# FFN up-projection: three pairs started early, in-place row combinations, and re-homed SBUF and PSUM tiles

A Trainium2 kernel in Tile, reviewed for correctness before it was run.

## The reference

~~~python
import jax, jax.numpy as jnp
from jax import lax
import numpy as np
D_MODEL = 1024
BATCH = 1
SEQ = 1024
DEPTH = 1
N_MEM = 256
EPS = 1e-6
MIX_WIDTH = D_MODEL
ATTN_WIDTH = MIX_WIDTH // 2
ATTN_HEAD_DIM = 64
ATTN_Q_HEADS = ATTN_WIDTH // ATTN_HEAD_DIM
ATTN_KV_HEADS = ATTN_Q_HEADS // 4
ATTN_KV_WIDTH = ATTN_KV_HEADS * ATTN_HEAD_DIM
WINDOW = 128
BLOCK = 128
HGRN_WIDTH = MIX_WIDTH - ATTN_WIDTH
HGRN_VAL_DIM = 128
HGRN_HEADS = HGRN_WIDTH // HGRN_VAL_DIM
HGRN_KEY_DIM = 128
HGRN_FDIM = HGRN_HEADS * HGRN_KEY_DIM
CHUNK = 64
IN_SPLITS = (ATTN_WIDTH, ATTN_KV_WIDTH, ATTN_KV_WIDTH, HGRN_FDIM, HGRN_FDIM, HGRN_WIDTH, HGRN_WIDTH)
IN_PROJ_WIDTH = sum(IN_SPLITS)
CA_HEADS = 4
CA_HEAD_DIM = D_MODEL // CA_HEADS
CA_WIDTH = CA_HEADS * CA_HEAD_DIM
D_FF = 2816
CONV_WIDTH = 3
kernel_name = "hybrid_swa_sink_hgrn2_memxattn_convffn"
def rms_norm(x, w):
    xf = x.astype(jnp.float32)
    y = xf * lax.rsqrt(jnp.mean(xf * xf, axis=-1, keepdims=True) + EPS)
    return (y * w.astype(jnp.float32)).astype(x.dtype)
def sliding_window_sink_attention(q, k, v, sinks):
    B, T, Hq, D = q.shape
    Hkv = k.shape[2]
    G = Hq // Hkv
    nb = T // BLOCK
    qb = q.reshape(B, nb, BLOCK, Hkv, G, D)
    def with_prev(t):
        tb = t.reshape(B, nb, BLOCK, Hkv, D)
        prev = jnp.pad(tb, ((0, 0), (1, 0), (0, 0), (0, 0), (0, 0)))[:, :-1]
        return jnp.concatenate([prev, tb], axis=2)
    kw, vw = with_prev(k), with_prev(v)
    s = jnp.einsum('bnqhgd,bnkhd->bnhgqk', qb, kw).astype(jnp.float32) * (D ** -0.5)
    qi = jnp.arange(BLOCK)[:, None]
    kj = jnp.arange(2 * BLOCK)[None, :]
    diff = qi + BLOCK - kj
    key_pos = jnp.arange(nb)[:, None, None] * BLOCK - BLOCK + kj[None]
    allowed = (diff >= 0) & (diff < WINDOW) & (key_pos >= 0)
    s = jnp.where(allowed[None, :, None, None], s, -jnp.inf)
    sink = sinks.astype(jnp.float32).reshape(Hkv, G)[None, None, :, :, None, None]
    sink = jnp.broadcast_to(sink, s.shape[:-1] + (1,))
    p = jax.nn.softmax(jnp.concatenate([s, sink], axis=-1), axis=-1)[..., :-1]
    o = jnp.einsum('bnhgqk,bnkhd->bnqhgd', p.astype(v.dtype), vw)
    return o.reshape(B, T, Hq * D)
def hgrn2_chunkwise(q, k, v, log_f):
    B, T, H, K = q.shape
    V = v.shape[-1]
    n = T // CHUNK
    def to_chunks(t):
        return t.reshape(B, n, CHUNK, H, t.shape[-1]).transpose(1, 0, 3, 2, 4)
    causal = jnp.tril(jnp.ones((CHUNK, CHUNK), dtype=bool))
    def step(S, xs):
        qc, kc, vc, gc = xs
        bc = jnp.cumsum(gc, axis=2)
        rel = bc[:, :, :, None, :] - bc[:, :, None, :, :]
        decay = jnp.exp(jnp.where(causal[:, :, None], rel, -jnp.inf))
        A = jnp.einsum('bhtk,bhsk,bhtsk->bhts', qc, kc, decay)
        o = jnp.einsum('bhts,bhsv->bhtv', A, vc) + jnp.einsum('bhtk,bhkv->bhtv', qc * jnp.exp(bc), S)
        b_last = bc[:, :, -1:, :]
        S = S * jnp.exp(b_last[:, :, 0, :])[..., None] + jnp.einsum(
            'bhsk,bhsv->bhkv', kc * jnp.exp(b_last - bc), vc)
        return S, o
    S0 = jnp.zeros((B, H, K, V), jnp.float32)
    _, o = lax.scan(step, S0, (to_chunks(q), to_chunks(k), to_chunks(v), to_chunks(log_f)))
    return o.transpose(1, 0, 3, 2, 4).reshape(B, T, H, V)
def hgrn2_group(q_raw, f_raw, i_raw, g_raw, lb, out_norm_w):
    B, T, _ = q_raw.shape
    f32 = jnp.float32
    q = jax.nn.silu(q_raw.astype(f32)).reshape(B, T, HGRN_HEADS, HGRN_KEY_DIM) * (HGRN_KEY_DIM ** -0.5)
    fr = f_raw.astype(f32)
    lb = lb.astype(f32)
    f = lb + (1.0 - lb) * jax.nn.sigmoid(fr)
    k = (1.0 - lb) * jax.nn.sigmoid(-fr)
    log_f = jnp.log(f)
    k = k.reshape(B, T, HGRN_HEADS, HGRN_KEY_DIM)
    log_f = log_f.reshape(B, T, HGRN_HEADS, HGRN_KEY_DIM)
    v = i_raw.astype(f32).reshape(B, T, HGRN_HEADS, HGRN_VAL_DIM)
    o = hgrn2_chunkwise(q, k, v, log_f)
    o = rms_norm(o, out_norm_w).reshape(B, T, HGRN_WIDTH)
    return (o * jax.nn.silu(g_raw.astype(f32))).astype(q_raw.dtype)
def memory_cross_attention(h, mem_n, wq, wk, wv, wo):
    B, T, _ = h.shape
    M = mem_n.shape[1]
    q = (h @ wq).reshape(B, T, CA_HEADS, CA_HEAD_DIM)
    k = (mem_n @ wk).reshape(B, M, CA_HEADS, CA_HEAD_DIM)
    v = (mem_n @ wv).reshape(B, M, CA_HEADS, CA_HEAD_DIM)
    s = jnp.einsum('bthd,bmhd->bhtm', q, k).astype(jnp.float32) * (CA_HEAD_DIM ** -0.5)
    p = jax.nn.softmax(s, axis=-1).astype(v.dtype)
    o = jnp.einsum('bhtm,bmhd->bthd', p, v).reshape(B, T, CA_WIDTH)
    return o @ wo
def conv_ffn(h, w_up, conv_w, conv_b, w_down):
    u = h @ w_up
    C = u.shape[-1]
    u = lax.conv_general_dilated(
        u, conv_w.reshape(CONV_WIDTH, 1, C).astype(u.dtype), window_strides=(1,),
        padding=[(CONV_WIDTH - 1, 0)], dimension_numbers=('NWC', 'WIO', 'NWC'),
        feature_group_count=C) + conv_b
    gate, val = jnp.split(u, 2, axis=-1)
    return (jax.nn.gelu(gate, approximate=True) * val) @ w_down
def setup_inputs(seed: int = 0) -> dict:
    key = jax.random.key(seed)
    ks = jax.random.split(key, 24)
    f32 = jnp.float32
    def w(k, shape, fan_in):
        return jax.random.normal(k, shape, f32) * (fan_in ** -0.5)
    def gain(k, shape):
        return 1.0 + 0.01 * jax.random.normal(k, shape, f32)
    return {
        "x": jax.random.normal(ks[0], (BATCH, SEQ, D_MODEL), f32),
        "mem": jax.random.normal(ks[1], (BATCH, N_MEM, D_MODEL), f32),
        "mix_pre_norm": gain(ks[2], (DEPTH, D_MODEL)),
        "w_in": w(ks[3], (DEPTH, D_MODEL, IN_PROJ_WIDTH), D_MODEL),
        "attn_sinks": 0.5 * jax.random.normal(ks[4], (DEPTH, ATTN_Q_HEADS), f32),
        "hgrn_lb_logits": 0.1 * jax.random.normal(ks[5], (DEPTH + 1, HGRN_FDIM), f32),
        "hgrn_out_norm": gain(ks[6], (DEPTH, HGRN_VAL_DIM)),
        "w_out": w(ks[7], (DEPTH, MIX_WIDTH, D_MODEL), MIX_WIDTH),
        "mix_post_norm": gain(ks[8], (DEPTH, D_MODEL)),
        "ca_pre_norm": gain(ks[9], (DEPTH, D_MODEL)),
        "mem_norm": gain(ks[10], (DEPTH, D_MODEL)),
        "ca_wq": w(ks[11], (DEPTH, D_MODEL, CA_WIDTH), D_MODEL),
        "ca_wk": w(ks[12], (DEPTH, D_MODEL, CA_WIDTH), D_MODEL),
        "ca_wv": w(ks[13], (DEPTH, D_MODEL, CA_WIDTH), D_MODEL),
        "ca_wo": w(ks[14], (DEPTH, CA_WIDTH, D_MODEL), CA_WIDTH),
        "ca_post_norm": gain(ks[15], (DEPTH, D_MODEL)),
        "ffn_pre_norm": gain(ks[16], (DEPTH, D_MODEL)),
        "ffn_w_up": w(ks[17], (DEPTH, D_MODEL, 2 * D_FF), D_MODEL),
        "ffn_conv_w": w(ks[18], (DEPTH, CONV_WIDTH, 2 * D_FF), CONV_WIDTH),
        "ffn_conv_b": 0.01 * jax.random.normal(ks[19], (DEPTH, 2 * D_FF), f32),
        "ffn_w_down": w(ks[20], (DEPTH, D_FF, D_MODEL), D_FF),
        "ffn_post_norm": gain(ks[21], (DEPTH, D_MODEL)),
    }
def reference(x, mem, mix_pre_norm, w_in, attn_sinks, hgrn_lb_logits, hgrn_out_norm, w_out,
              mix_post_norm, ca_pre_norm, mem_norm, ca_wq, ca_wk, ca_wv, ca_wo, ca_post_norm,
              ffn_pre_norm, ffn_w_up, ffn_conv_w, ffn_conv_b, ffn_w_down, ffn_post_norm):
    B, T, _ = x.shape
    lower_bounds = jnp.cumsum(jax.nn.softmax(hgrn_lb_logits.astype(jnp.float32), axis=0), axis=0)
    split_points = list(np.cumsum(IN_SPLITS)[:-1])
    for l in range(DEPTH):
        h = rms_norm(x, mix_pre_norm[l])
        z = h @ w_in[l]
        q_a, k_a, v_a, q_h, f_h, i_h, g_h = jnp.split(z, split_points, axis=-1)
        attn = sliding_window_sink_attention(
            q_a.reshape(B, T, ATTN_Q_HEADS, ATTN_HEAD_DIM),
            k_a.reshape(B, T, ATTN_KV_HEADS, ATTN_HEAD_DIM),
            v_a.reshape(B, T, ATTN_KV_HEADS, ATTN_HEAD_DIM),
            attn_sinks[l])
        rec = hgrn2_group(q_h, f_h, i_h, g_h, lower_bounds[l], hgrn_out_norm[l])
        m = jnp.concatenate([attn.astype(x.dtype), rec.astype(x.dtype)], axis=-1) @ w_out[l]
        x = x + rms_norm(m, mix_post_norm[l])
        h = rms_norm(x, ca_pre_norm[l])
        mem_n = rms_norm(mem, mem_norm[l])
        c = memory_cross_attention(h, mem_n, ca_wq[l], ca_wk[l], ca_wv[l], ca_wo[l])
        x = x + rms_norm(c, ca_post_norm[l])
        h = rms_norm(x, ffn_pre_norm[l])
        y = conv_ffn(h, ffn_w_up[l], ffn_conv_w[l], ffn_conv_b[l], ffn_w_down[l])
        x = x + rms_norm(y, ffn_post_norm[l])
    return x
_first_inputs = setup_inputs
def setup_inputs(seed=0):
    import zlib
    import numpy as np
    out = dict(_first_inputs(seed))
    spreads = {}
    factors = {'mix_pre_norm': 4.723,
     'attn_sinks': 29.971,
     'hgrn_lb_logits': 5.487,
     'hgrn_out_norm': 6.959,
     'mix_post_norm': 7.471,
     'ca_pre_norm': 8.0,
     'mem_norm': 6.035,
     'ca_post_norm': 53.811,
     'ffn_pre_norm': 54.418,
     'ffn_conv_b': 54.055,
     'ffn_post_norm': 64.0}
    for name, (base, spread) in spreads.items():
        noise = np.random.default_rng([zlib.crc32(name.encode()), seed]).standard_normal(out[name].shape)
        drawn = base * np.exp(spread * noise) if base else spread * noise
        out[name] = __import__('jax').numpy.asarray(drawn.astype(out[name].dtype))
    for name, factor in factors.items():
        out[name] = (out[name] * factor).astype(out[name].dtype)
    return out
_narrow_inputs = setup_inputs
def setup_inputs(seed=0):
    out = dict(_narrow_inputs(seed))
    wider = {'ca_post_norm': 5.14, 'ffn_pre_norm': 5.96, 'ffn_conv_b': 5.94, 'ffn_post_norm': 8.08}
    for name, times in wider.items():
        mean = out[name].mean()
        out[name] = (mean + times * (out[name] - mean)).astype(out[name].dtype)
    return out
_drawn_inputs = setup_inputs
def setup_inputs(seed=0):
    import zlib
    import numpy as np
    out = dict(_drawn_inputs(seed))
    spreads = {}
    factors = {}
    for name, (base, spread) in spreads.items():
        noise = np.random.default_rng([zlib.crc32(name.encode()), seed]).standard_normal(out[name].shape)
        drawn = base * np.exp(spread * noise) if base else spread * noise
        out[name] = __import__('jax').numpy.asarray(drawn.astype(out[name].dtype))
    for name, factor in factors.items():
        out[name] = (out[name] * factor).astype(out[name].dtype)
    return out
~~~

## The kernel before

This version passed the check below.

Parts that the change does not touch are left out, as marked.

~~~python
from contextlib import ExitStack
import numpy as np
import concourse.bass as bass
import concourse.tile as tile
from concourse import mybir
from concourse._compat import with_exitstack
F32 = mybir.dt.float32
F32R = mybir.dt.float32r
U8 = mybir.dt.uint8
AF = mybir.ActivationFunctionType
ALU = mybir.AluOpType
AX = mybir.AxisListType
PSUM = bass.MemoryType.PSUM
DRAM = bass.MemoryType.DRAM
P = 128
T = 1024
D = 1024
NM = 256
NB = T // P
KD = D // P
DFF = 2816
NF = DFF // P
EPS = 1e-6
NEG = -1e30
LEVELS = (1, 2, 4, 8, 16)
SWA_WAIT = 3
LEV_WAIT = 2
C_QA, C_KA, C_VA, C_QH, C_FH, C_IH, C_GH = 0, 512, 640, 768, 1280, 1792, 2304
@with_exitstack
def tile_layer(ctx: ExitStack, tc: tile.TileContext, a: dict, out: bass.AP):
    nc = tc.nc
    pe, act, dve, pool, sp = nc.tensor, nc.scalar, nc.vector, nc.gpsimd, nc.sync
    cpool = ctx.enter_context(tc.tile_pool(name="cpool", bufs=1))
    up = ctx.enter_context(tc.tile_pool(name="up", bufs=43))
    hs = ctx.enter_context(tc.tile_pool(name="hs", bufs=3))
    hh = ctx.enter_context(tc.tile_pool(name="hh", bufs=3))
    st = ctx.enter_context(tc.tile_pool(name="st", bufs=4))
    pj_pool = ctx.enter_context(tc.tile_pool(name="pj", bufs=2, space=PSUM))
    sm_pool = ctx.enter_context(tc.tile_pool(name="sm", bufs=4, space=PSUM))
    dram = ctx.enter_context(tc.tile_pool(name="dram", bufs=1, space=DRAM))
    count = [0]
    def nm(s):
        count[0] += 1
        return f"{s}_{count[0]}"
    def U(s, shape=(P, 1024), dt=F32):
        return up.tile(list(shape), dt, tag="u", name=nm(s))
    def HS(s, shape=(P, 1024), dt=F32):
        return hs.tile(list(shape), dt, tag="hs", name=nm(s))
    def HH(s, shape=(P, 1024), dt=F32):
        return hh.tile(list(shape), dt, tag="hh", name=nm(s))
    def ST(s, n):
        return st.tile([P, n], F32, tag=f"{s}{n}", name=nm(s))
    def PJ(s, shape=(P, 1024)):
        return pj_pool.tile(list(shape), F32, tag="pj", name=nm(s))
    def SM(s, shape=(P, 512)):
        return sm_pool.tile(list(shape), F32, tag="sm", name=nm(s))
    def split(src, hi, lo, eng=dve):
        act.copy(hi, src)
        eng.tensor_tensor(lo, src, hi.bitcast(F32), op=ALU.subtract)
    def split_u(src, s, shape=(P, 1024), eng=dve):
        hi, lo = U(s + "h", shape, F32R), U(s + "l", shape, F32R)
        split(src, hi, lo, eng)
        return hi, lo
    def rstd(ss, n=1, eps=EPS):
        r = ST("rstd", n)
        pool.tensor_scalar(r, ss, eps, None, op0=ALU.add)
        pool.tensor_tensor(r, r, mhalf[:, :n], op=ALU.pow)
        return r
    def mean_sq(src, junk):
        ss = ST("ss", 1)
        act.activation(junk, src, AF.Square, scale=1.0 / 32, accum_out=ss)
        return ss
    def bcast_row(v, s, alloc):
        t = alloc(s)
        sp.dma_start(t, v.rearrange("(a n) -> a n", a=1).to_broadcast([P, D]))
        return t
    late = tc.keep_in_program_order
    ident = cpool.tile([P, P], F32, name="ident")
    dve.memset(ident, 0.0)
    pool.affine_select(out=ident, in_=ident, compare_op=ALU.not_equal, fill=1.0,
                       base=0, pattern=[[-1, P]], channel_multiplier=1)
    mhalf = cpool.tile([P, 8], F32, name="mhalf")
# ... lines 83 to 87 left out
    def tok_norm(xt, wrow, h):
        r = rstd(mean_sq(xt, h if h is not xt else U("sq")))
        dve.scalar_tensor_tensor(h, xt, r[:, 0:1], wrow, op0=ALU.mult, op1=ALU.mult)
        return h
    def new_half(s):
        return [(U(s + "h", (P, 2, 512), F32R), U(s + "l", (P, 2, 512), F32R)) for _ in range(4)]
    def turn_block(h, dst, b):
        c = slice(b * P, (b + 1) * P)
        for g in range(2):
            ps = SM("tp", (P, 4, P))
            for i in range(4):
                ft = g * 4 + i
                pe.transpose(ps[:, i, :], h[:, ft * P:(ft + 1) * P], ident)
            for i in range(2):
                act.copy(dst[2 * g + i][0][:, :, c], ps[:, 2 * i:2 * i + 2, :])
            for i in range(2):
                hi, lo = dst[2 * g + i]
                dve.tensor_tensor(lo[:, :, c], ps[:, 2 * i:2 * i + 2, :], hi[:, :, c].bitcast(F32), op=ALU.subtract)
    w_in, w_out, w_up, w_dn = a["w_in"], a["w_out"], a["ffn_w_up"], a["ffn_w_down"]
    def cols(w, *cs):
# ... lines 108 to 119 left out
    for k in range(KD):
        order.append(cols(a["ca_wv"], (P * k, P)))
        order.append(rows(w_out, (64 * k, 64), (256 + 64 * k, 64)) if k < 4 else rows(w_out, (P * k, P)))
    order += [cols(a["ca_wq"], (P * i, P)) for i in range(KD)]
    order += [rows(a["ca_wo"], (P * k, P)) for k in range(KD)]
# ... lines 125 to 127 left out
    def load_next():
        kind, arg = order[len(loaded)]
        if kind == "rows":
            t, o = (HS if arg[0][0] is a["ca_wo"] else U)("w"), 0
            for w, r, n in arg:
                sp.dma_start(t[o:o + n], w[r:r + n, :])
                o += n
        elif kind == "cols":
            t, o = U("w", (P, KD, P)), 0
            for w, c, n in arg:
                sp.dma_start(t[:, :, o:o + n], w[:, c:c + n].rearrange("(k p) n -> p k n", p=P))
                o += n
        elif kind == "wide":
            t = [U("w", (P, 4, 256)) for _ in range(2)]
            for i in range(2):
# ... lines 143 to 148 left out
    def ahead(la, sa):
        while len(loaded) < min(taken[0] + la, cap[0]):
            load_next()
        while len(ready) < min(taken[0] + sa, cap[0]):
# ... lines 153 to 155 left out
            if kind == "wide":
                t = [split_u(t[i], "w", (P, 4, 256)) for i in range(2)]
            else:
                t = split_u(t, "w", (P, KD, P) if kind == "cols" else (P, 1024),
                            pool if n == 0 or arg[0][0] is a["ca_wo"] and n % 2 else dve)
            ready.append(t)
    def weight(la=3, sa=1):
# ... lines 163 to 189 left out
    def feat(ps, wp, hts):
        whi, wlo = wp
        for k in range(KD):
# ... lines 193 to 197 left out
            tick()
    def to_tokens(src, s):
        dst = U(s, (P, NB, P))
        ps = PJ("tt", (P, NB, P))
        for b in range(NB):
            pe.transpose(ps[:, b, :], src[:, b * P:(b + 1) * P], ident)
        act.copy(dst, ps)
        return dst
    def wide_block(ps, wp, hts, tb):
# ... lines 207 to 224 left out
    xs += [load_x(tb, U) for tb in range(4, 8)]
    ps_k = PJ("pk")
    va, vh0 = U("va", (P, NB, P)), U("vh", (P, NB, P))
    for tb in range(2):
        tok_norm(xs[tb], wrow, xs[tb])
    for q in range(4):
# ... lines 231 to 236 left out
        if q < 3:
            for tb in (2 * q + 2, 2 * q + 3):
                tok_norm(xs[tb], wrow, xs[tb])
        else:
            ahead(3, 1)
        feat_part(ps_k, first[0], hT, q * 256, 256)
        if q % 2 == 0:
            ps_v = PJ("pv", (P, 4, 256))
        for tb in (2 * q, 2 * q + 1):
            wide_block(ps_v, first[1], hT, tb)
        if q % 2 == 1:
            act.copy(va[:, 2 * q - 2:2 * q + 2, :], ps_v[:, :, :P])
            act.copy(vh0[:, 2 * q - 2:2 * q + 2, :], ps_v[:, :, P:])
    ka = U("ka")
    act.copy(ka, ps_k)
    pv1 = HH("pv1", (P, 2, P))
    par = cpool.tile([P, 192], F32, name="par")
    late(sp.dma_start(pv1[0:1, 0, :], a["hgrn_out_norm"].rearrange("(r n) -> r n", n=P)))
    late(sp.dma_start(pv1[1:9, 0, :], a["hgrn_lb_logits"].rearrange("l (r n) -> (l r) n", n=P)))
    late(sp.dma_start(pv1[9:53, 0, :], a["ffn_conv_b"].rearrange("(r n) -> r n", n=P)))
    late(sp.dma_start(pv1[53:97, 0, :], a["ffn_conv_w"][0].rearrange("(r n) -> r n", n=P)))
    late(sp.dma_start(pv1[0:44, 1, :], a["ffn_conv_w"][1].rearrange("(r n) -> r n", n=P)))
    late(sp.dma_start(pv1[44:88, 1, :], a["ffn_conv_w"][2].rearrange("(r n) -> r n", n=P)))
    pst = SM("pst")
    pe.transpose(pst[:, 0:97], pv1[:97, 0, :], ident[:97, :97])
    pe.transpose(pst[:, 97:185], pv1[:88, 1, :], ident[:88, :88])
    late(dve.tensor_copy(par[:, :185], pst[:, :185]))
    for i in range(3):
        c = 53 + 44 * i + NF
        dve.tensor_scalar(par[:, c:c + NF], par[:, c:c + NF], -1.0, None, op0=ALU.mult)
    onw = cpool.tile([P, 1], F32, name="onw")
    dve.tensor_scalar(onw, par[:, 0:1], float(P ** 0.5), None, op0=ALU.mult)
    def conv_b(j):
        return par[:, 9 + j:10 + j]
    def conv_w(i, j):
        c = 53 + 44 * i + j
        return par[:, c:c + 1]
    lbm = cpool.tile([P, 4], F32, name="lbm")
    lb = cpool.tile([P, 4], F32, name="lb")
    omlb = cpool.tile([P, 4], F32, name="omlb")
    ksc = cpool.tile([P, 4], F32, name="ksc")
    e0 = cpool.tile([P, 8], F32, name="e0")
    dve.tensor_tensor(lbm, par[:, 1:5], par[:, 5:9], op=ALU.max)
    dve.tensor_tensor(e0[:, 0:4], par[:, 1:5], lbm, op=ALU.subtract)
    dve.tensor_tensor(e0[:, 4:8], par[:, 5:9], lbm, op=ALU.subtract)
    act.activation(e0, e0, AF.Exp)
    dve.tensor_tensor(lbm, e0[:, 0:4], e0[:, 4:8], op=ALU.add)
    dve.reciprocal(lbm, lbm)
    dve.tensor_tensor(lb, e0[:, 0:4], lbm, op=ALU.mult)
    dve.tensor_tensor(omlb, e0[:, 4:8], lbm, op=ALU.mult)
    dve.tensor_scalar(ksc, omlb, float(P ** -0.5), None, op0=ALU.mult)
    sink = cpool.tile([P, 8], F32, name="sink")
    late(sp.dma_start(sink, a["attn_sinks"].rearrange("(a n) -> a n", a=1).to_broadcast([P, 8])))
    swam = cpool.tile([P, 2 * P], F32, name="swam")
    late(sp.dma_start(swam, a["swa_mask"]))
    lvm = cpool.tile([P, 6, 32], U8, name="lvm")
    lvf = HS("lvf", (P, 6, 32))
    late(sp.dma_start(lvf, a["lev_mask"]))
    late(dve.tensor_copy(lvm, lvf))
    AT = cpool.tile([P, NB, P], F32, name="AT")
    late(pool.memset(AT, 0.0))
    Ad = cpool.tile([P, NB, 32], F32, name="Ad")
    late(pool.memset(Ad, 0.0))
    HEADS = (slice(0, 64), slice(64, P))
    def head_split(src, s):
        hi, lo = [U(s + "s", (P, 1024), F32R) for _ in range(2)], U(s + "l", (P, 1024), F32R)
        for h, r in enumerate(HEADS):
            act.copy(hi[h][r], src[r])
            dve.tensor_tensor(lo[r], src[r], hi[h][r].bitcast(F32), op=ALU.subtract)
        return hi, lo
    kah, kal = head_split(ka, "ka")
    for h, r in enumerate(HEADS):
        sp.dma_start(kah[h][HEADS[1 - h]].bitcast(F32), kah[h][r].bitcast(F32))
    def q_split(src):
        hi, lo = head_split(src, "qa")
        for h, r in enumerate(HEADS):
            sp.dma_start(hi[h][HEADS[1 - h]].bitcast(F32), lo[r].bitcast(F32))
        return hi
    mT = [None] * 8
    def swa(j, q):
        for g in range(2):
            s = [HS("s", (P, 2, 2, 2 * P)) for _ in range(2)]
            mx = ST("mx", 8)
            for i in range(2):
                pss = [SM("s", (P, 2, 2 * P)) for _ in range(2)]
                first = g == 0 and i == 0
                for b in range(2):
                    n = g * 4 + 2 * i + b
                    lo = P if n == 0 else 0
                    qc, kc = slice(n * P, (n + 1) * P), slice((n - 1) * P + lo, (n + 1) * P)
                    for h in range(2):
                        pe.matmul(pss[h][:, b, lo:], q[h][:, qc], kah[h][:, kc], start=True, stop=False)
                    for h, r in enumerate(HEADS):
                        pe.matmul(pss[h][:, b, lo:], q[h][r, qc], kal[r, kc], start=False, stop=True)
                if first:
                    pool.memset(s[i][:, 0, :, :P], NEG)
                for h in range(2):
                    if first:
                        parts = ((0, 1, P), (1, 2, 0))
                    else:
                        parts = ((0, 2, 0),)
                    for b0, b1, lo in parts:
                        dve.scalar_tensor_tensor(
                            s[i][:, b0:b1, h, lo:], pss[h][:, b0:b1, lo:], 0.125,
                            swam[:, lo:].rearrange("p (a k) -> p a k", a=1)
                            .to_broadcast([P, b1 - b0, 2 * P - lo]),
                            op0=ALU.mult, op1=ALU.add)
                yield
            for i in range(2):
# ... lines 346 to 349 left out
            nmx = ST("nmx", 8)
            dve.tensor_scalar(nmx, mx, -1.0, None, op0=ALU.mult)
            es = ST("es", 8)
            dve.tensor_tensor(es.rearrange("p (a k) -> p a k", k=2), sk,
                              mx3, op=ALU.subtract)
            act.activation(es, es, AF.Exp)
            sm = ST("sum", 8)
            for b in range(4):
                for h in range(2):
                    c = 2 * b + h
                    t = s[b // 2][:, b % 2, h]
                    act.activation(t, t, AF.Exp, bias=nmx[:, c:c + 1], accum_out=sm[:, c:c + 1])
            dve.tensor_tensor(sm, sm, es, op=ALU.add)
            ri = ST("ri", 8)
            dve.reciprocal(ri, sm)
            for b in range(4):
                t = s[b // 2][:, b % 2]
                dve.tensor_tensor(t, t, ri[:, 2 * b:2 * b + 2].rearrange("p (a k) -> p a k", k=1)
                                   .to_broadcast([P, 2, 2 * P]), op=ALU.mult)
            for _ in range(SWA_WAIT):
                yield
            po = SM("po", (P, 4, P))
            for b in range(4):
                n = g * 4 + b
                kbs = (1,) if n == 0 else (0, 1)
                pt = SM("pt", (P, 2, 2, P))
                ptt = HS("ptt", (P, 2, 2, P))
                for h in range(2):
                    for kb in kbs:
                        pe.transpose(pt[:, h, kb, :], s[b // 2][:, b % 2, h, kb * P:(kb + 1) * P], ident)
                act.copy(ptt[:, :, kbs[0]:, :], pt[:, :, kbs[0]:, :])
                yield
                for h in range(2):
                    r = slice(64 * h, 64 * h + 64)
                    for kb in kbs:
                        pe.matmul(po[r, b, :], va[:, n - 1 + kb, r], ptt[:, h, kb, :],
                                  start=(kb == kbs[0]), stop=(kb == 1))
            act.copy(mT[j][:, g * 512:(g + 1) * 512], po)
    def hgrn(j, f, qP, kS, v):
        Tt = HH("Tt")
        def v3(t, h):
            return t.rearrange("p (n w h) -> p n w h", w=2, h=h)
        for li, h in enumerate((0,) + LEVELS):
            ps = SM("lv", (P, NB, 32))
            for c in range(NB):
                for b in range(4):
                    o = c * P + b * 32
                    pe.matmul(ps[b * 32:(b + 1) * 32, c, :], kS[:, o:o + 32], qP[:, o:o + 32],
                              start=True, stop=True, tile_position=(0, b * 32))
            dve.copy_predicated(Ad, lvm[:, li:li + 1, :].to_broadcast([P, NB, 32]), ps)
            if h == 0:
                dve.tensor_tensor(qP, qP, f, op=ALU.mult)
                tot, off = f, 0
            else:
                tot, off = merge(qP, kS, tot, Tt, off, h)
            for _ in range(LEV_WAIT):
                yield
        for b in range(4):
            pool.tensor_copy(AT[b * 32:(b + 1) * 32, :, b * 32:(b + 1) * 32],
                             Ad[b * 32:(b + 1) * 32])
        ps = SM("lv", (P, NB, 32))
        for c in range(NB):
            for b in (0, 2):
                o = c * P + b * 32
                pe.matmul(ps[b * 32:(b + 1) * 32, c, :], kS[:, o:o + 32], qP[:, o + 32:o + 64],
                          start=True, stop=True, tile_position=(0, b * 32))
        for b in (0, 2):
            act.copy(AT[b * 32:(b + 1) * 32, :, b * 32 + 32:b * 32 + 64], ps[b * 32:(b + 1) * 32])
        tot, off = merge(qP, kS, tot, Tt, off, 32)
        for _ in range(LEV_WAIT):
            yield
        ps = SM("lv", (P, NB, 64))
        for c in range(NB):
            o = c * P
            pe.matmul(ps[:64, c, :], kS[:, o:o + 64], qP[:, o + 64:o + P], start=True, stop=True)
        act.copy(AT[:64, :, 64:], ps[:64])
        tot, off = merge(qP, kS, tot, Tt, off, 64)
        for _ in range(LEV_WAIT):
            yield
        S = HH("S", (P, NB, P))
        kT = HH("kT", (P, NB, P))
        for g in range(2):
            ps = SM("kt", (P, 4, P))
            for b in range(4):
                c = g * 4 + b
                if c < NB - 1:
                    pe.transpose(ps[:, b, :], kS[:, c * P:(c + 1) * P], ident)
            e = 4 if g == 0 else 3
            act.copy(kT[:, g * 4:g * 4 + e, :], ps[:, :e])
            yield
        for g in range(2):
            ps = SM("ds", (P, 4, P))
            for b in range(4):
                c = g * 4 + b
                if c == NB - 1:
                    break
                pe.matmul(ps[:, b, :], kT[:, c, :], v[:, c, :], start=True, stop=True)
                if c == 0:
                    dve.tensor_copy(S[:, 1, :], ps[:, b, :])
                else:
                    dve.scalar_tensor_tensor(S[:, c + 1, :], S[:, c, :], Tt[:, off + c:off + c + 1],
                                             ps[:, b, :], op0=ALU.mult, op1=ALU.add)
            yield
        ons = []
        for g in range(2):
            po = SM("o", (P, 4, P))
            ss = ST("oss", 4)
            for b in range(4):
                c = g * 4 + b
                pe.matmul(po[:, b, :], AT[:, c, :], v[:, c, :], start=True, stop=(c == 0))
                if c > 0:
                    pe.matmul(po[:, b, :], qP[:, c * P:(c + 1) * P], S[:, c, :], start=False, stop=True)
            on = HH("on", (P, 4, P))
            for b in range(4):
                act.activation(on[:, b, :], po[:, b, :], AF.Square, accum_out=ss[:, b:b + 1])
            r = rstd(ss, 4, EPS * P)
            dve.tensor_tensor(on, po, r.rearrange("p (a k) -> p a k", k=1).to_broadcast([P, 4, P]),
                              op=ALU.mult)
            ons.append(on)
            yield
        for _ in range(2):
            yield
        for g in range(2):
            pt = SM("ot", (P, 4, P))
            for b in range(4):
                pe.transpose(pt[:, b, :], ons[g][:, b, :], ident)
            m = mT[4 + j][:, g * 512:(g + 1) * 512]
            dve.scalar_tensor_tensor(m, pt.rearrange("p a k -> p (a k)"), onw[:, 0:1], m,
                                     op0=ALU.mult, op1=ALU.mult)
            yield
    def merge(qP, kS, tot, Tt, off, h):
        n = T // h
        src = tot[:, off:off + n] if tot is Tt else tot
        t2 = src.rearrange("p (n w) -> p n w", w=2)
        q4 = qP.rearrange("p (n w h) -> p n w h", w=2, h=h)
# ... lines 485 to 563 left out
    cvd = dram.tile([4, P, 2, NM], F32, name="cvd")
# ... lines 565 to 594 left out
    def tok_mm(ps, lhs, rhs):
        for k in range(KD):
            lhi, llo = lhs[k]
            rhi, rlo = rhs[k]
            for j, (l, r) in enumerate(((lhi, rhi), (lhi, rlo), (llo, rhi))):
                for ch in range(2):
                    pe.matmul(ps[:, ch * 512:(ch + 1) * 512], l, r[:, ch * 512:(ch + 1) * 512],
                              start=(k == 0 and j == 0), stop=(k == KD - 1 and j == 2))
    def post(src, wrow, xt, alloc):
        y = alloc("y")
        r = rstd(mean_sq(src, y))
# ... lines 606 to 610 left out
    x1d = dram.tile([NB, P, D], F32, name="x1d")
# ... lines 612 to 617 left out
    def out_mm(m):
        ps = PJ("po")
        tok_mm(ps, m, wo)
        return ps
# ... lines 622 to 629 left out
    pend, ms = None, [out_split(0), out_split(1)]
    for tb in range(NB):
        ps = out_mm(ms.pop(0))
        if tb + 2 < NB:
            ms.append(out_split(tb + 2))
        if pend is not None:
            out_post(*pend)
        if tb == NB - 2:
            cap[0] = len(order)
            ahead(3, 1)
        pend = (tb, ps)
    VW = []
# ... lines 642 to 647 left out
    PT = [[] for _ in range(4)]
    qT = [None] * KD
    def query(i):
        w, ps = weight(), PJ("cq")
        feat(ps, w, hT)
        qT[i] = split_u(ps, "cq")
    w2 = [weight(3, 2), weight(3, 1)]
    ps2 = [PJ("cq"), PJ("cq")]
    for half in range(2):
        for i in range(2):
# ... lines 658 to 662 left out
    def scores(h):
        kh, kl = split_u(ckT[h // 2][:, (h % 2) * 2:(h % 2) * 2 + 2, :], "ck", (P, 2, NM))
        p = [HH("p", (P, 4, NM)) for _ in range(2)]
        for t2 in range(4):
            ps = SM("sc", (P, 2, NM))
            for i in range(2):
                c = slice((2 * t2 + i) * P, (2 * t2 + i + 1) * P)
# ... lines 670 to 677 left out
            dve.tensor_reduce(mx, ps, axis=AX.X, op=ALU.max)
            dve.tensor_scalar(mx, mx, -1.0 / 16, None, op0=ALU.mult)
            sm = ST("csum", 2)
            pt = p[t2 // 2][:, (t2 % 2) * 2:(t2 % 2) * 2 + 2, :]
# ... lines 682 to 686 left out
            dve.tensor_tensor(pt, pt, ri.rearrange("p (a k) -> p a k", k=1).to_broadcast([P, 2, NM]),
                              op=ALU.mult)
        for _ in range(3):
            yield
        for half in range(2):
            hi, lo = U("pth", (P, 2, 512), F32R), U("ptl", (P, 2, 512), F32R)
            for mt in range(2):
                ps = SM("tp")
                for b in range(4):
                    pe.transpose(ps[:, b * P:(b + 1) * P], p[half][:, b, mt * P:(mt + 1) * P], ident)
# ... lines 697 to 706 left out
    lanes[0].append(scores(3))
    cur = cv0, [weight(3, 2) for _ in range(2)]
    for h in range(4):
        (vh, vl), wr = cur
        for mt in range(2):
            ps = PJ("vw")
            for d in range(2):
                for j, (l, r) in enumerate(((vh, wr[d][0]), (vh, wr[d][1]), (vl, wr[d][0]))):
# ... lines 715 to 720 left out
            if mt == 0 and h < 3:
                cur = vw_prep(h + 1)
    drain()
    w_post = bcast_row(a["ca_post_norm"], "wpost", HS)
    w_pre = bcast_row(a["ffn_pre_norm"], "wpre", HH)
    x2d = dram.tile([NB, P, D], F32, name="x2d")
    gd = dram.tile([NF, P, T], F32, name="gd")
    hR = []
    def att_mm(tb):
        ps = PJ("co")
        c = slice((tb % 4) * P, (tb % 4 + 1) * P)
        tok_mm(ps, [(PT[h][tb // 4][0][:, mt, c], PT[h][tb // 4][1][:, mt, c])
                    for h in range(4) for mt in range(2)], VW)
        return ps
    def att_post(tb, ps):
# ... lines 736 to 744 left out
        for g in range(2):
            pt = SM("tp", (P, 4, P))
            for i in range(4):
                ft = g * 4 + i
                pe.transpose(pt[:, i, :], h[:, ft * P:(ft + 1) * P], ident)
            for i in range(2):
                act.copy(hR[tb // 4][2 * g + i][:, :, c], pt[:, 2 * i:2 * i + 2, :])
    raws, pw = {}, {}
    def up_load(j):
        if j >= NF or j in raws:
            return
        ts = [U("w", (P, KD, P)) for _ in range(2)]
        for t, c in zip(ts, (P * j, DFF + P * j)):
            sp.dma_start(t, w_up[:, c:c + P].rearrange("(k p) n -> p k n", p=P))
        raws[j] = ts
    def prep_a(j):
        if j >= NF:
            return
        up_load(j)
        ga, va_ = raws[j]
        hi, lo = split_u(ga, "w", (P, KD, P))
        pw[j] = {1: (hi[:, :4], lo[:, :4]), 2: (hi[:, 4:], lo[:, 4:])}
    def prep_s1(j):
        if j >= NF:
            return
        ga, va_ = raws[j]
        s = U("s", (P, 2, 4, P))
        pool.tensor_tensor(s[:, 0], va_[:, :4], va_[:, 4:], op=ALU.add)
        pool.tensor_tensor(s[:, 1], s[:, 0], ga[:, :4], op=ALU.add)
        hi, lo = split_u(s, "s", (P, 2, 4, P))
        pw[j][5], pw[j][6] = (hi[:, 0], lo[:, 0]), (hi[:, 1], lo[:, 1])
        raws[j].append(s)
    def prep_s2(j):
        if j >= NF:
            return
        ga, va_, s12 = raws[j]
        s = U("s", (P, 2, 4, P))
        pool.tensor_tensor(s[:, 1], s12[:, 1], ga[:, 4:], op=ALU.add)
        pool.tensor_tensor(s[:, 0], ga[:, :4], va_[:, :4], op=ALU.add)
        hi, lo = split_u(s, "s", (P, 2, 4, P))
        pw[j][7], pw[j][3] = (hi[:, 0], lo[:, 0]), (hi[:, 1], lo[:, 1])
        w = U("w", (P, KD, P), F32R)
        split(va_[:, 4:], w[:, :4], w[:, 4:])
        pw[j][4] = (w[:, :4], w[:, 4:])
        raws[j] = None
    tq = {}
    def row_split(n, src):
        r = [split_u(t, "t", (P, 2, 512)) for t in src]
        tq[n] = ([x[0] for x in r], [x[1] for x in r])
    tf = {n: None for n in (5, 6, 7, 4)}
    def rows_piece(c):
        b11, b21, b12, b22 = hR[0][:2], hR[0][2:], hR[1][:2], hR[1][2:]
        if not tf[5]:
            for n in tf:
                tf[n] = [U("tf", (P, 2, 512)) for _ in range(2)]
            for n in (5, 3, 7, 6, 4):
                tq[n] = [[U("th", (P, 2, 512), F32R) for _ in range(2)],
                         [U("tl", (P, 2, 512), F32R) for _ in range(2)]]
        def parts(n, src):
            for i in range(2):
                split(src[i][:, :, c], tq[n][0][i][:, :, c], tq[n][1][i][:, :, c])
        for i in range(2):
            dve.tensor_tensor(tf[5][i][:, :, c], b11[i][:, :, c], b12[i][:, :, c], op=ALU.subtract)
            pool.tensor_tensor(tf[7][i][:, :, c], b22[i][:, :, c], b12[i][:, :, c], op=ALU.subtract)
        parts(5, tf[5])
        for i in range(2):
            dve.scalar_tensor_tensor(tf[6][i][:, :, c], tf[5][i][:, :, c], -1.0, b22[i][:, :, c],
                                     op0=ALU.mult, op1=ALU.subtract)
        parts(6, tf[6])
        parts(3, b22)
        parts(7, tf[7])
        for i in range(2):
            dve.scalar_tensor_tensor(tf[4][i][:, :, c], tf[6][i][:, :, c], -1.0, b21[i][:, :, c],
                                     op0=ALU.mult, op1=ALU.subtract)
        parts(4, tf[4])
    def prod(ps, j, n, start, stop):
        (wh, wl), (th, tl) = pw[j].pop(n), tq[n]
        m = 0
        for k in range(4):
            for l, r in ((wh, th), (wh, tl), (wl, th)):
                pe.matmul(ps, l[:, k, :], r[k // 2][:, k % 2, :], start=start and m == 0,
                          stop=stop and m == 11, skip_group_check=True)
                m += 1
    def conv(u, j, c):
        act.activation(c, u, AF.Identity, scale=conv_w(2, j), bias=conv_b(j))
        dve.scalar_tensor_tensor(c[:, 1:], u[:, :T - 1], conv_w(1, j), c[:, 1:],
                                 op0=ALU.mult, op1=ALU.add)
        dve.scalar_tensor_tensor(c[:, 2:], u[:, :T - 2], conv_w(0, j), c[:, 2:],
                                 op0=ALU.mult, op1=ALU.add)
    class Pair:
        def __init__(self, j):
            self.j = j
            self.xz = PJ("xz", (P, 2, 512))
            self.ug, self.uv = HS("ug"), HH("uv")
        def q1(self):
            prod(self.xz[:, 0], self.j, 1, True, True)
            act.copy(self.ug[:, :512], self.xz[:, 0])
        def q2(self):
            y = SM("y")
            prod(y, self.j, 2, True, True)
            dve.tensor_tensor(self.ug[:, :512], y, self.ug[:, :512], op=ALU.add)
        def q5(self):
            prod(self.xz[:, 1], self.j, 5, True, True)
            act.copy(self.uv[:, 512:], self.xz[:, 1])
        def q6(self):
            prod(self.xz[:, 0], self.j, 6, False, True)
            act.copy(self.ug[:, 512:], self.xz[:, 0])
        def q3(self):
            prod(self.xz[:, 1], self.j, 3, False, True)
            dve.tensor_tensor(self.ug[:, 512:], self.xz[:, 1], self.ug[:, 512:], op=ALU.add)
        def q7(self):
            prod(self.xz[:, 0], self.j, 7, False, True)
            dve.tensor_tensor(self.uv[:, 512:], self.xz[:, 0], self.uv[:, 512:], op=ALU.add)
        def q4(self):
            prod(self.xz[:, 0], self.j, 4, False, True)
            act.copy(self.uv[:, :512], self.xz[:, 0])
        def gate(self):
            self.g = HS("c")
            conv(self.ug, self.j, self.g)
            act.activation(self.g, self.g, AF.Gelu_apprx_tanh)
        def value(self):
            c = HH("c")
            conv(self.uv, NF + self.j, c)
            dve.tensor_tensor(self.g, self.g, c, op=ALU.mult)
            sp.dma_start(gd[self.j], self.g)
    pend = None
    for tb in range(NB):
        ps = att_mm(tb)
        if pend is not None:
            att_post(*pend)
        if tb == 5:
            row_split(1, hR[0][:2])
        if tb == 6:
            prep_a(0)
        pend = (tb, ps)
    att_post(*pend)
    row_split(2, hR[0][2:])
    pairs = [Pair(0), Pair(1)]
    pairs[0].q1()
    pairs[0].q2()
    prep_a(1)
    pairs[1].q1()
    pairs[1].q2()
    rows_piece(slice(0, 384))
    prep_s1(0)
    rows_piece(slice(384, 512))
    prep_s2(0)
    tf = None
    pairs[0].q5()
    pairs[0].q6()
    prep_s1(1)
    prev, cur = None, pairs[0]
    for j in range(NF):
        if j == 1:
            cur.q5()
            prev.q4()
            prev.value()
            prep_a(j + 1)
            cur.q6()
        elif j > 1:
            cur = Pair(j)
            cur.q1()
            cur.q5()
            prev.q4()
            prev.value()
            cur.q2()
            prep_a(j + 1)
            cur.q6()
        if j:
            prep_s1(j + 1)
        cur.q3()
        cur.q7()
        cur.gate()
        prep_s2(j + 1)
        prev, cur = cur, pairs[1]
    w_fpost = bcast_row(a["ffn_post_norm"], "wfp", U)
    chunks = [tuple(range(c, min(c + 4, NF))) for c in range(0, NF, 4)]
    dn = {}
    def dn_prep(j):
        g, w = HS("g"), HH("wd")
        sp.dma_start(w, w_dn[j * P:(j + 1) * P, :])
        sp.dma_start(g, gd[j])
        dn[j] = split_u(g, "g"), split_u(w, "wd")
    dn_prep(0)
    prev.q4()
    for j in chunks[0][1:]:
        dn_prep(j)
    prev.value()
    yacc = [None] * NB
    def finish(tb, yw, ss, xt):
        r = ST("rstd", 1)
        pool.tensor_scalar(r, ss[:, 0:1], ss[:, 1:2], EPS, op0=ALU.add, op1=ALU.add)
        pool.tensor_tensor(r, r, mhalf[:, :1], op=ALU.pow)
        for ch in range(2):
            c = slice(ch * 512, (ch + 1) * 512)
            dve.scalar_tensor_tensor(yw[:, c], yw[:, c], r[:, 0:1], xt[:, c], op0=ALU.mult, op1=ALU.add)
            sp.dma_start(out[tb * P:(tb + 1) * P, c], yw[:, c])
    for n, js in enumerate(chunks):
        last, fin = n == len(chunks) - 1, None
        junk = U("junk") if last else None
        nxt = [] if last else list(chunks[n + 1])
        for tb in range(NB):
            if yacc[tb] is None:
                yacc[tb] = U("yacc")
            if last:
                xt, yw, ss = HH("x2"), HS("yw"), ST("ss", 2)
                sp.dma_start(xt, x2d[tb])
            if tb % 2 == 1 and nxt:
                dn_prep(nxt.pop(0))
            for ch in range(2):
                c = slice(ch * 512, (ch + 1) * 512)
                ps = SM("dn")
                m = 0
                for j in js:
                    (ghi, glo), (whi, wlo) = dn[j]
                    for l, r in ((ghi, whi), (ghi, wlo), (glo, whi)):
                        pe.matmul(ps, l[:, tb * P:(tb + 1) * P], r[:, c],
                                  start=(m == 0), stop=(m == 3 * len(js) - 1))
                        m += 1
                y = yacc[tb][:, c]
                if n == 0:
                    act.copy(y, ps)
                else:
                    dve.tensor_tensor(y, ps, y, op=ALU.add)
                if last:
                    act.activation(junk[:, c], y, AF.Square, scale=1.0 / 32, accum_out=ss[:, ch:ch + 1])
                    dve.tensor_tensor(yw[:, c], y, w_fpost[:, c], op=ALU.mult)
            if last:
                if fin is not None:
                    finish(*fin)
                fin = (tb, yw, ss, xt)
# ... lines 976 to 979 left out
_INS = ['x', 'mem', 'mix_pre_norm', 'w_in', 'attn_sinks', 'hgrn_lb_logits', 'hgrn_out_norm',
# ... lines 981 to 993 left out
def kernel(**inputs):
    import concourse.bacc as _bacc
    from concourse.bass_utils import run_bass_kernel_spmd as _run
    nc = _bacc.Bacc("TRN2", target_bir_lowering=False, num_devices=1)
    arrays, args = {}, {}
    data = {}
    for name in _INS:
        v = np.asarray(inputs[name])
        data[name] = v if name == 'hgrn_lb_logits' else v[0]
    data.update(_constants())
    for name, v in data.items():
        v = np.ascontiguousarray(v)
        arrays[f"in_{name}"] = v
        args[name] = nc.dram_tensor(f"in_{name}", v.shape, mybir.dt.from_np(v.dtype),
                                    kind="ExternalInput").ap()
    out = nc.dram_tensor("out_0", (T, D), F32, kind="ExternalOutput").ap()
    with tile.TileContext(nc) as tc:
        tile_layer(tc, args, out)
    r = _run(nc, [arrays], core_ids=[0])
    return r.results[0]["out_0"].reshape(1, T, D)
~~~

## The change

The change keeps the tensor engine busy while the row combinations of the seven-product up-projection are being built. It runs the first two products of three column pairs, instead of two, ahead of `rows_piece`. To make room, the combinations are formed in place in the `hR` blocks instead of in eight separate `tf` tiles, and `AT` moves from `cpool` into the shared "u" slots, which grow to 44. The third early pair keeps its two accumulators in single-bank `SM` tiles because both `PJ` slots are taken, and the main loop becomes uniform over all pairs.

~~~diff
--- before.py
+++ after.py
@@ -30,9 +30,9 @@
 def tile_layer(ctx: ExitStack, tc: tile.TileContext, a: dict, out: bass.AP):
     nc = tc.nc
     pe, act, dve, pool, sp = nc.tensor, nc.scalar, nc.vector, nc.gpsimd, nc.sync
     cpool = ctx.enter_context(tc.tile_pool(name="cpool", bufs=1))
-    up = ctx.enter_context(tc.tile_pool(name="up", bufs=43))
+    up = ctx.enter_context(tc.tile_pool(name="up", bufs=44))
     hs = ctx.enter_context(tc.tile_pool(name="hs", bufs=3))
     hh = ctx.enter_context(tc.tile_pool(name="hh", bufs=3))
     st = ctx.enter_context(tc.tile_pool(name="st", bufs=4))
     pj_pool = ctx.enter_context(tc.tile_pool(name="pj", bufs=2, space=PSUM))
@@ -292,9 +292,9 @@
     lvm = cpool.tile([P, 6, 32], U8, name="lvm")
     lvf = HS("lvf", (P, 6, 32))
     late(sp.dma_start(lvf, a["lev_mask"]))
     late(dve.tensor_copy(lvm, lvf))
-    AT = cpool.tile([P, NB, P], F32, name="AT")
+    AT = U("AT", (P, NB, P))
     late(pool.memset(AT, 0.0))
     Ad = cpool.tile([P, NB, 32], F32, name="Ad")
     late(pool.memset(Ad, 0.0))
     HEADS = (slice(0, 64), slice(64, P))
@@ -790,34 +790,31 @@
     tq = {}
     def row_split(n, src):
         r = [split_u(t, "t", (P, 2, 512)) for t in src]
         tq[n] = ([x[0] for x in r], [x[1] for x in r])
-    tf = {n: None for n in (5, 6, 7, 4)}
     def rows_piece(c):
         b11, b21, b12, b22 = hR[0][:2], hR[0][2:], hR[1][:2], hR[1][2:]
-        if not tf[5]:
-            for n in tf:
-                tf[n] = [U("tf", (P, 2, 512)) for _ in range(2)]
-            for n in (5, 3, 7, 6, 4):
+        def parts(n, src):
+            if n not in tq:
                 tq[n] = [[U("th", (P, 2, 512), F32R) for _ in range(2)],
                          [U("tl", (P, 2, 512), F32R) for _ in range(2)]]
-        def parts(n, src):
             for i in range(2):
                 split(src[i][:, :, c], tq[n][0][i][:, :, c], tq[n][1][i][:, :, c])
         for i in range(2):
-            dve.tensor_tensor(tf[5][i][:, :, c], b11[i][:, :, c], b12[i][:, :, c], op=ALU.subtract)
-            pool.tensor_tensor(tf[7][i][:, :, c], b22[i][:, :, c], b12[i][:, :, c], op=ALU.subtract)
-        parts(5, tf[5])
+            x, y, z = b11[i][:, :, c], b12[i][:, :, c], b22[i][:, :, c]
+            dve.tensor_tensor(x, x, y, op=ALU.subtract)
+            pool.tensor_tensor(y, z, y, op=ALU.subtract)
+        parts(5, b11)
+        parts(3, b22)
         for i in range(2):
-            dve.scalar_tensor_tensor(tf[6][i][:, :, c], tf[5][i][:, :, c], -1.0, b22[i][:, :, c],
-                                     op0=ALU.mult, op1=ALU.subtract)
-        parts(6, tf[6])
-        parts(3, b22)
-        parts(7, tf[7])
+            x = b11[i][:, :, c]
+            dve.scalar_tensor_tensor(x, x, -1.0, b22[i][:, :, c], op0=ALU.mult, op1=ALU.subtract)
+        parts(6, b11)
+        parts(7, b12)
         for i in range(2):
-            dve.scalar_tensor_tensor(tf[4][i][:, :, c], tf[6][i][:, :, c], -1.0, b21[i][:, :, c],
-                                     op0=ALU.mult, op1=ALU.subtract)
-        parts(4, tf[4])
+            x = b11[i][:, :, c]
+            dve.scalar_tensor_tensor(x, x, -1.0, b21[i][:, :, c], op0=ALU.mult, op1=ALU.subtract)
+        parts(4, b11)
     def prod(ps, j, n, start, stop):
         (wh, wl), (th, tl) = pw[j].pop(n), tq[n]
         m = 0
         for k in range(4):
@@ -833,32 +830,38 @@
                                  op0=ALU.mult, op1=ALU.add)
     class Pair:
         def __init__(self, j):
             self.j = j
-            self.xz = PJ("xz", (P, 2, 512))
+            if j == 2:
+                self.x, self.z = SM("x"), None
+            else:
+                xz = PJ("xz", (P, 2, 512))
+                self.x, self.z = xz[:, 0], xz[:, 1]
             self.ug, self.uv = HS("ug"), HH("uv")
         def q1(self):
-            prod(self.xz[:, 0], self.j, 1, True, True)
-            act.copy(self.ug[:, :512], self.xz[:, 0])
+            prod(self.x, self.j, 1, True, True)
+            act.copy(self.ug[:, :512], self.x)
         def q2(self):
             y = SM("y")
             prod(y, self.j, 2, True, True)
             dve.tensor_tensor(self.ug[:, :512], y, self.ug[:, :512], op=ALU.add)
         def q5(self):
-            prod(self.xz[:, 1], self.j, 5, True, True)
-            act.copy(self.uv[:, 512:], self.xz[:, 1])
+            if self.z is None:
+                self.z = SM("z")
+            prod(self.z, self.j, 5, True, True)
+            act.copy(self.uv[:, 512:], self.z)
         def q6(self):
-            prod(self.xz[:, 0], self.j, 6, False, True)
-            act.copy(self.ug[:, 512:], self.xz[:, 0])
+            prod(self.x, self.j, 6, False, True)
+            act.copy(self.ug[:, 512:], self.x)
         def q3(self):
-            prod(self.xz[:, 1], self.j, 3, False, True)
-            dve.tensor_tensor(self.ug[:, 512:], self.xz[:, 1], self.ug[:, 512:], op=ALU.add)
+            prod(self.z, self.j, 3, False, True)
+            dve.tensor_tensor(self.ug[:, 512:], self.z, self.ug[:, 512:], op=ALU.add)
         def q7(self):
-            prod(self.xz[:, 0], self.j, 7, False, True)
-            dve.tensor_tensor(self.uv[:, 512:], self.xz[:, 0], self.uv[:, 512:], op=ALU.add)
+            prod(self.x, self.j, 7, False, True)
+            dve.tensor_tensor(self.uv[:, 512:], self.x, self.uv[:, 512:], op=ALU.add)
         def q4(self):
-            prod(self.xz[:, 0], self.j, 4, False, True)
-            act.copy(self.uv[:, :512], self.xz[:, 0])
+            prod(self.x, self.j, 4, False, True)
+            act.copy(self.uv[:, :512], self.x)
         def gate(self):
             self.g = HS("c")
             conv(self.ug, self.j, self.g)
             act.activation(self.g, self.g, AF.Gelu_apprx_tanh)
@@ -878,46 +881,38 @@
             prep_a(0)
         pend = (tb, ps)
     att_post(*pend)
     row_split(2, hR[0][2:])
-    pairs = [Pair(0), Pair(1)]
-    pairs[0].q1()
-    pairs[0].q2()
-    prep_a(1)
-    pairs[1].q1()
-    pairs[1].q2()
+    early = [Pair(j) for j in range(3)]
+    for j in range(3):
+        early[j].q1()
+        early[j].q2()
+        if j < 2:
+            prep_a(j + 1)
     rows_piece(slice(0, 384))
     prep_s1(0)
     rows_piece(slice(384, 512))
     prep_s2(0)
-    tf = None
-    pairs[0].q5()
-    pairs[0].q6()
-    prep_s1(1)
-    prev, cur = None, pairs[0]
+    prev = None
     for j in range(NF):
-        if j == 1:
-            cur.q5()
+        cur = early[j] if j < 3 else Pair(j)
+        if j > 2:
+            cur.q1()
+        cur.q5()
+        if prev:
             prev.q4()
             prev.value()
+        if j > 2:
+            cur.q2()
+        if j > 1:
             prep_a(j + 1)
-            cur.q6()
-        elif j > 1:
-            cur = Pair(j)
-            cur.q1()
-            cur.q5()
-            prev.q4()
-            prev.value()
-            cur.q2()
-            prep_a(j + 1)
-            cur.q6()
-        if j:
-            prep_s1(j + 1)
+        cur.q6()
+        prep_s1(j + 1)
         cur.q3()
         cur.q7()
         cur.gate()
         prep_s2(j + 1)
-        prev, cur = cur, pairs[1]
+        prev = cur
     w_fpost = bcast_row(a["ffn_post_norm"], "wfp", U)
     chunks = [tuple(range(c, min(c + 4, NF))) for c in range(0, NF, 4)]
     dn = {}
     def dn_prep(j):
~~~

## The check

The check is the build for the chip, then a run in the instruction-level simulator with its race detector on. The run must end, and the outputs must be finite and agree with the reference within bounds. The ways it can end:

A. it passes
B. a data race: two accesses to the same memory (SBUF, PSUM or DRAM) that nothing orders, a PSUM bank conflict among them
C. a semaphore race: a wait that different increments can meet, or an increment or clear that is not ordered with a wait and can change what the wait sees
D. deadlock or hang: instructions wait on each other for ever, whether the build finds the cycle, the simulator stops, or the run times out
E. NaN or inf turns up in an output or on the way
F. wrong values: finite, but they differ from the reference by more than the check allows
G. a read of memory that was never written or still holds another tile's data, or an access out of bounds
H. the build refuses the kernel: no space, an operand or instruction that the hardware rules do not allow, or a check of the builder such as low-precision accumulation
I. the chip stops the program with an error

## The review, before the run

**SBUF space.** `AT` is `[P, 8, 128]` fp32, or 4096 bytes per partition. `cpool` loses that and `up` gains one 4096-byte slot, so the total is unchanged.

**In-place combinations.** The algebra holds.
- `b11` becomes b11−b12, which is operand 5. It then becomes −(b11−b12)−b22 (operand 6), and then b11−b12+b22−b21 (operand 4).
- `b12` becomes b22−b12 (operand 7). `parts(3, b22)` reads an unmodified block.
- Operands 1 and 2 were copied earlier by `row_split` into their own tiles.
- The vector read of `y` precedes the Pool write of `y`. Each `parts` read precedes the next overwrite of the same columns. These are tracked tile dependencies.
- The two column slices are disjoint, and `if n not in tq` allocates each operand once.

**"u" slots.** There are 28 operand tiles, 8 `hR` tiles and 6 raw weight tiles, which makes 42. `prep_s1(0)` adds 3, for 45 against 44. The second `rows_piece` needs no new tile and may run first, which frees `b11`, `b21`, `b12` and `b22` (8 tiles). This is tight but can be resolved. Inside the loop the count is about 40.

**PSUM.** `PJ` uses 2×2 banks and `SM` uses 4.
- Pairs 0 and 1 fill `PJ`. Pair 2 takes an `SM` bank for `x` at `q1` and another for `z` at `q5`, which leaves two or more for `y`.
- Pair 3 needs a `PJ` slot only after `prev.q4()` of pair 0.
- The Trainium skill's PSUM page says that a starting matmul clears the written bits of its whole bank. Here `x` and `z` lie in different banks in both layouts, so `q6`, `q7`, `q4` and `q3` accumulate onto the right partial sums.

**Loop order.** `prep_a(1)` and `prep_a(2)` run early, and `prep_a(3)` onward runs from `j > 1`. Every `pw[j]` entry is made before `prod` pops it. The last pair's `q4` and `value` still follow the loop.

**"hh" slots.** First writes come in the order uv0, uv1, c0, uv2, c1. At most three are live (uv0, uv1, c0), and c0 with uv0 are freed by `value`. That fits 3.

**"hs" slots: the place that deserves the least trust.** The pool still has `bufs=3`, and every pair takes `self.ug = HS("ug")`. `q1` makes the first write with `act.copy(self.ug[:, :512], self.x)`.

The new prologue runs `early[j].q1()` for j = 0, 1, 2 before any gate. ug0, ug1 and ug2 therefore each hold a slot, and all three are taken.

The first loop trip then reaches `cur.gate()`, which does `self.g = HS("c")` and `conv(self.ug, self.j, self.g)`. The first write of g0 is `act.activation(c, u, AF.Identity, ...)`, and its input is ug0. So g0 needs a fourth slot while ug0 must still be alive.

- ug0 is freed only after all of `conv`, whose first instruction waits for g0's slot.
- ug1 is freed only after `gate` of pair 1, which writes g1.
- ug2 is freed only after `gate` of pair 2, which writes g2.
- g1 and g2 use the same tag and come after g0 in first-write order.

No holder can leave before g0 gets a slot, so this is a cycle. Reordering does not help, because first writes of one tag keep code order and ug2 comes before g0.

The old code held ug0 and ug1, and g0 took the third slot. From pair 2 on it had g of the previous pair, the current ug and then the current g, which never exceeds three. The change provided "u" and PSUM space for the third early pair but no "hs" slot. The slot allocator should report this while the kernel is built, before any simulation.

**Numerics.** The sums are the same as before, in the same precision.

Chances: A 4%, B 1%, C 0.5%, D 91%, E 0.5%, F 1%, G 0.5%, H 1%, I 0.5%.

Forecast: D

## The result

The version deadlocked.

~~~text
DeadlockException: Deadlock detected!
Tile c_1034_7630 (needed by I-7631, InstActivation from kernel.py::826) is waiting for a slot of tag 'hs' of pool 'hs' (bufs=3); all of that tag's slots are held by ug_985_7373, ug_988_7376, ug_991_7379.
Tile c_1049_7765 (needed by I-7766, InstActivation from kernel.py::826) is waiting for a slot of tag 'hh' of pool 'hh' (bufs=3); all of that tag's slots are held by c_1039_7671, uv_989_7377, uv_992_7380.
Tile xz_1096_8102 (needed by I-8105, InstMatmult from kernel.py::822) is waiting for a slot of tag 'pj' of pool 'pj' (bufs=2); all of that tag's slots are held by xz_1062_7840, xz_1079_7971.
Tile sl_1090_8058 (needed by I-8060, InstTensorTensor from kernel.py::59) is waiting for a slot of tag 'u' of pool 'up' (bufs=44); all of that tag's slots are held by s_1088_8054, sh_1055_7795, sh_1059_7833, sh_1072_7926, sh_1076_7964, sh_1089_8057, sl_1056_7796, sl_1060_7834, sl_1073_7927, sl_1077_7965, th_1004_7482, th_1005_7483, th_1008_7490, th_1009_7491, th_1012_7500, th_1013_7501, th_1016_7508, th_1017_7509, th_1020_7518, th_1021_7519, th_946_7157, th_948_7161, th_980_7364, th_982_7368, tl_1006_7484, tl_1007_7485, tl_1010_7492, tl_1011_7493, tl_1014_7502, tl_1015_7503, tl_1018_7510, tl_1 [cut]
If the tiles on a line above must be live at the same time, raise bufs= for their tag or give some of them another tag.
  line 1005, in kernel: with tile.TileContext(nc) as tc:
~~~

## The repair

A later version passed the same check. Against the failing version:

~~~diff
--- before.py
+++ after.py
@@ -830,27 +830,28 @@
                                  op0=ALU.mult, op1=ALU.add)
     class Pair:
         def __init__(self, j):
             self.j = j
             if j == 2:
                 self.x, self.z = SM("x"), None
             else:
                 xz = PJ("xz", (P, 2, 512))
                 self.x, self.z = xz[:, 0], xz[:, 1]
-            self.ug, self.uv = HS("ug"), HH("uv")
+            self.ug = (U if j == 2 else HS)("ug")
         def q1(self):
             prod(self.x, self.j, 1, True, True)
             act.copy(self.ug[:, :512], self.x)
         def q2(self):
             y = SM("y")
             prod(y, self.j, 2, True, True)
             dve.tensor_tensor(self.ug[:, :512], y, self.ug[:, :512], op=ALU.add)
         def q5(self):
+            self.uv = HH("uv")
             if self.z is None:
                 self.z = SM("z")
             prod(self.z, self.j, 5, True, True)
             act.copy(self.uv[:, 512:], self.z)
         def q6(self):
             prod(self.x, self.j, 6, False, True)
             act.copy(self.ug[:, 512:], self.x)
         def q3(self):
             prod(self.z, self.j, 3, False, True)
~~~

## Which parts matter

Each of these was run through the same check:

- only the part of the repair at lines 848 to 848 (from `if self.z is None:`) of the failing version: deadlocked, as before

## Why

**The fault.** The pool is opened as `hs = ctx.enter_context(tc.tile_pool(name="hs", bufs=3))`. The change left it at three slots but raised the number of pairs started early to three. Each pair takes `self.ug, self.uv = HS("ug"), HH("uv")`, and its `q1` first writes that tile with `act.copy(self.ug[:, :512], self.x)`.

**Order in the code.**
- The holders come first. The prologue loop over `early[j].q1()` writes the `ug` of pairs 0, 1 and 2, and this fills the tag.
- The waiter comes later. In trip 0, `cur.gate()` does `self.g = HS("c")`, and `conv` first writes it with `act.activation(c, u, AF.Identity, ...)`.

**Why no holder can leave.**
- Pair 0's `ug` is the input of that same activation and of the two instructions after it in `conv`, so it cannot be released first.
- The `ug` of pair 1 is last read by pair 1's `gate`, and that of pair 2 by pair 2's `gate`.
- Each of those gates writes its own `HS("c")`, which comes after pair 0's in the tag's order.

The wait closes on itself. The message's first `Tile` line names the waiter and its holders: `c_1034_7630`, for an activation at line 826, waits on `hs`, held by `ug_985_7373, ug_988_7376, ug_991_7379`. `Pair(0)`, `Pair(1)` and `Pair(2)` each draw three names in a row (`xz` or `x`, then `ug`, then `uv`), which gives those three `ug` numbers.

The old code held two early `ug` tiles, and pair 0's `c` took the third slot. From pair 2 on it held the previous pair's `g`, the current `ug` and the current `g`.

**The other lines of the message follow from the first.** Counting the name numbers on from `c_1034` gives these places:
- `c_1039` is pair 0's `value` tile in trip 1. It stays because `dve.tensor_tensor(self.g, self.g, c, op=ALU.mult)` needs the `g` that never got a slot. `c_1049`, pair 1's `value` tile in trip 2, therefore waits on `hh` behind `c_1039`, `uv_989` and `uv_992`.
- `xz_1062` and `xz_1079` belong to pairs 3 and 4. Their `ug` tiles queue on `hs` behind `c_1034`, so `xz_1096` of pair 5 finds no `pj` slot.
- `sl_1090` comes from `prep_s1(5)` in trip 4. The "u" slots that the message lists hold the row operands that every pair reads, operands prepared for the stalled pairs 3 to 5, and pair 5's sum tile.

**What repairs it.** The line `self.ug = (U if j == 2 else HS)("ug")` puts the third early `ug` in the "u" pool. Then `hs` holds two early `ug` tiles plus pair 0's `g`. The convolution frees pair 0's `ug`, pair 1's `g` can take that slot, and the chain moves. This cures the fault, because the tile that made the fourth simultaneous demand no longer competes. The "u" pool carried the extra tile at `bufs=44`, since the repaired version passed.

**What does not repair it.** Adding `self.uv = HH("uv")` in `q5`, the part at line 848, was run alone and deadlocked as before. A slot is given at first write, and the first write of `uv` was already in `q5`, so moving the call should not change when the slot is taken.

**What is not settled.** The `ug` change alone, with `HH("uv")` kept in `__init__`, was not run. As printed it cannot stand alone, because the same line loses the assignment of `self.uv`. Raising `hs` to `bufs=4` was not run either. The tool's list for "u" is cut off.

## On a chip

Nothing reaches a chip from this version: the exception is raised in building, at `with tile.TileContext(nc) as tc:`. This rests on the tool's message and the code, where three slots cannot hold the four tiles that must be live together.

## The review in hindsight

The review was right, in both the letter and the cause. The deciding step was to count first writes per tag across the new prologue: "ug0, ug1 and ug2 therefore each hold a slot, and all three are taken." It then asked what the next first write of that tag needs: "g0 needs a fourth slot while ug0 must still be alive." It also closed the escape by reordering, noting that first writes of one tag keep code order. The tool's first line names the same waiter and the same three holders.

Its count for "hh" ("That fits 3") is not contradicted by the `hh` line of the message. That line shows `c_1039` stuck because its multiply needs pair 0's `g`, which is a result of the `hs` cycle. The same holds for its "u" and `PJ` counts, whose waiting tiles belong to pair 5, piled up behind the stall. The repaired version passed with `hh`, `PJ` and "u" at the same sizes, and with one more tile in "u".

No real flaw shows in the step that carried the forecast.

## What to carry to other kernels

When a change starts one more unit of work ahead of a loop, recount every tag that the unit writes, not only the pools that the change enlarged. For each tag, list first writes in code order and ask whether the next one needs a slot while its own input, or a tile waiting on a later write of the same tag, still holds one. In a long deadlock message, place each waiter in code order first: here the earliest one was the cause, and the lines for the other three pools were its consequences.
